# A change to a kernel

A Trainium2 kernel in Tile for eight cores. Each change is traced through the code before it is run; then its result is given, and at the end why.

## The inputs

From the reference program:

~~~python
D_MODEL = 1024
BATCH = 1
SEQ = 1024
DEPTH = 1
N_META = 16
S5_WIDTH = D_MODEL // 2
S5_GROUP = 16
S5_GROUPS = S5_WIDTH // S5_GROUP
S5_STATE = 64
N_HEADS = D_MODEL // 128
HEAD_DIM = 64
V_DIM = 2 * HEAD_DIM
ATTN_WIDTH = N_HEADS * V_DIM
QK_WIDTH = N_HEADS * 2 * HEAD_DIM
REL_BUCKETS = 32
REL_MAX_DIST = 128
Q_BLOCK = 128
D_FF = 4 * D_MODEL
EPS = 1e-6
OFF_U = 0
OFF_Q = OFF_U + S5_WIDTH
OFF_K = OFF_Q + QK_WIDTH
OFF_V = OFF_K + QK_WIDTH
OFF_GS = OFF_V + ATTN_WIDTH
OFF_GA = OFF_GS + D_MODEL
IN_COLS = OFF_GA + D_MODEL
kernel_name = "hybrid_s5_diffattn_gated_encoder"
~~~

The reference program's inputs, by name, type and shape, before any split over the cores:

~~~text
x: bfloat16 [1, 1024, 1024]
meta_tokens: bfloat16 [16, 1024]
rel_bias_table: bfloat16 [32, 8]
norm_mix: bfloat16 [1, 1024]
w_in: bfloat16 [1, 1024, 5632]
s5_lambda_re: bfloat16 [1, 2, 32, 64]
s5_lambda_im: bfloat16 [1, 2, 32, 64]
s5_log_step: bfloat16 [1, 2, 32]
s5_b_re: bfloat16 [1, 2, 32, 64, 16]
s5_b_im: bfloat16 [1, 2, 32, 64, 16]
s5_c_re: bfloat16 [1, 2, 32, 16, 64]
s5_c_im: bfloat16 [1, 2, 32, 16, 64]
s5_d: bfloat16 [1, 512]
w_glu_a: bfloat16 [1, 512, 1024]
w_glu_b: bfloat16 [1, 512, 1024]
q_norm: bfloat16 [1, 64]
k_norm: bfloat16 [1, 64]
lambda_q1: bfloat16 [1, 64]
lambda_k1: bfloat16 [1, 64]
lambda_q2: bfloat16 [1, 64]
lambda_k2: bfloat16 [1, 64]
attn_subln: bfloat16 [1, 128]
w_attn_out: bfloat16 [1, 1024, 1024]
w_o: bfloat16 [1, 1024, 1024]
norm_ff: bfloat16 [1, 1024]
w_ff1: bfloat16 [1, 1024, 4096]
w_ff2: bfloat16 [1, 4096, 1024]
~~~

## The kernel

This version passes the check below. Parts that the changes do not touch are left out, as marked.

~~~python
import math
import numpy as np
import concourse.bass as bass
import concourse.tile as tile
from concourse import mybir
F32 = mybir.dt.float32
BF = mybir.dt.bfloat16
FH = mybir.dt.float16
AF = mybir.ActivationFunctionType
OP = mybir.AluOpType
AX = mybir.AxisListType
GR = [list(range(8))]
EPS = 1e-6
MAGIC = 12582912.0
# ... lines 15 to 20 stand in the diff
        "s5_lambda_re": (None, None, ALL, None),
        "s5_lambda_im": (None, None, ALL, None),
        "s5_log_step": (None, None, ALL),
        "s5_b_re": (None, None, ALL, None, None),
        "s5_b_im": (None, None, ALL, None, None),
        "s5_c_re": (None, None, ALL, None, None),
        "s5_c_im": (None, None, ALL, None, None),
# ... lines 28 to 39 left out
def kernel(tc: tile.TileContext, ins: dict, outs: list) -> None:
    nc = tc.nc
    V, A, G, PE, SP = nc.vector, nc.scalar, nc.gpsimd, nc.tensor, nc.sync
# ... lines 43 to 48 left out
    for ch in range(17):
# ... lines 50 to 53 left out
        for pp in range(128):
            if ok[pp]:
                oh[bk[pp], ch * 128 + pp] = 1.0
# ... lines 57 to 62 left out
    kk = np.broadcast_to(np.arange(NCH, dtype=np.float32)[None], (128, NCH)).copy()
# ... lines 64 to 66 left out
    d_fc = nc.inline_tensor(f32c, name="d_fc")
    frow = nc.dram_tensor("frow_d", [2176], BF)
    pid = nc.partition_id()
    W = ins["w_in"][0].rearrange("(o p) c -> p o c", p=128)
    X = ins["x"][0]
    with tc.sbuf_pool(name="cst", bufs=1) as cst, \
            tc.sbuf_pool(name="ring", bufs=7) as ring, \
# ... lines 74 to 81 stand in the diff
        idb = cst.tile([128, 128], BF, name="idb")
        idh = ck[:, 0:128]
        blk = ck[:, 128:256]
        one = ck[:, 256:384]
        nmix = cst.tile([128, 8], BF, name="nmix")
        nmixf = cst.tile([128, 8], F32, name="nmixf")
        nff = cst.tile([128, 8], BF, name="nff")
        nfff = cst.tile([128, 8], F32, name="nfff")
        hng = cst.tile([128, 8, 128], FH, name="hng")
        hnL = cst.tile([128, 8, 128], FH, name="hnL")
        epst = cst.tile([128, 1], F32, name="epst")
        xo = cst.tile([128, 1024], BF, name="xo")
        oT = cst.tile([128, 8, 128], FH, name="oT")
        oR = cst.tile([128, 8, 128], FH, name="oR")
        yL = cst.tile([64, 8, 128], BF, name="yL")
        yR = cst.tile([64, 8, 128], BF, name="yR")
        yF = cst.tile([128, 4, 128], BF, name="yF")
        sg = cst.tile([128, 2, 8, 128], FH, name="sg")
        NB = 7
        loads = []
        for i in range(4):
            loads.append(([128, 8, 512], W[:, :, 3584 + 512 * i:3584 + 512 * i + 512]))
        loads.append(([128, 4, 1024], ins["w_glu_a"][0].rearrange("(o p) c -> p o c", p=128)))
        loads.append(([128, 4, 1024], ins["w_glu_b"][0].rearrange("(o p) c -> p o c", p=128)))
        for nm, n in (("w_attn_out", 2), ("w_o", 2), ("w_ff1", 8)):
            wv = ins[nm][0].rearrange("(o p) c -> p o c", p=128)
            for i in range(n):
                loads.append(([128, 8, 512], wv[:, :, 512 * i:512 * i + 512]))
        w2v = ins["w_ff2"][0].rearrange("(o p) c -> p o c", p=128)
        for n in range(4):
            for kh in range(2):
                loads.append(([128, 16, 256], w2v[:, 16 * kh:16 * kh + 16, 256 * n:256 * n + 256]))
        chunks = {}
        def load(j, pool=None, dep=None, tag=None):
            shp, src = loads[j]
            if pool is None:
                t = ring.tile(shp, BF, name="ws", tag="ws")
            elif tag:
                t = pool.tile(shp, BF, name=tag, tag=tag)
            else:
                t = pool.tile(shp, BF, name="w2_%d" % j)
            if dep is not None:
                G.tensor_copy(t[0:1, 0, 0:1], dep)
            q = shp[1] // 4
            for b in range(4):
                SP.dma_start(out=t[:, q * b:q * b + q], in_=src[:, q * b:q * b + q])
            chunks[j] = t
        p0c = tc.sbuf_pool(name="p0", bufs=1, side="right")
        p0 = p0c.__enter__()
        with tc.sbuf_pool(name="p1", bufs=1) as p1:
            wraw = p0.tile([128, 8, 448], BF, name="wraw")
            wq = p0.tile([128, 8, 448], FH, name="wq")
            mt = p0.tile([16, 1024], BF, name="mt")
            ohs = p0.tile([32, 17 * 128], FH, name="ohs")
            tab = p0.tile([32, 1], BF, name="tab")
            SP.dma_start(out=xo[:], in_=X[:, :])
            A.dma_start(out=ck[:], in_=d_cpk[:, :])
            A.dma_start(out=nmix[:], in_=ins["norm_mix"][0].rearrange("(o p) -> p o", p=128))
            A.dma_start(out=mt[:], in_=ins["meta_tokens"][:, :])
            SP.dma_start(out=wraw[:, :, 0:64], in_=W[:, :, bass.ds(pid * 64, 64)])
            for j in (1, 0, 2):
                SP.dma_start(out=wraw[:, :, 64 + 128 * j:192 + 128 * j],
                             in_=W[:, :, bass.ds(pid * 128 + 512 + 1024 * j, 128)])
            par = p1.tile([128, 3, 4], BF, name="par")
            fc = p1.tile([128, 4 * NPW + NCH], F32, name="fc")
            Bt = p1.tile([128, 2, 4, 16], BF, name="Bt")
            Ct = p1.tile([16, 2, 4, 128], BF, name="Ct")
            Dt = p1.tile([16, 4], BF, name="Dt")
            for g2 in range(2):
                G.dma_start(out=par[64 * g2:64 * g2 + 64, 2],
                            in_=bass.AP(ins["s5_log_step"], g2, [[0, 64], [2, 4]]))
            for a, nm in enumerate(("s5_lambda_re", "s5_lambda_im")):
                G.dma_start(out=par[:, a], in_=bass.AP(ins[nm], 0, [[1, 128], [128, 4]]))
            G.dma_start(out=fc[:], in_=d_fc[:, :])
            SP.dma_start(out=tab[:], in_=ins["rel_bias_table"][:, :])
            SP.dma_start(out=ohs[:], in_=d_oh[:, :])
            lq = p1.tile([128, 4, 64], BF, name="lq")
            gqk = p1.tile([128, 2], BF, name="gqk")
            for a, nm in enumerate(("q_norm", "k_norm")):
                for t in range(2):
                    SP.dma_start(out=gqk[64 * t:64 * t + 64, a:a + 1], in_=bass.AP(ins[nm], 0, [[1, 64], [1, 1]]))
            for a, nm in enumerate(("lambda_q1", "lambda_k1", "lambda_q2", "lambda_k2")):
                SP.dma_start(out=lq[:, a], in_=bass.AP(ins[nm], 0, [[0, 128], [1, 64]]))
            gsub = p1.tile([128, 1], BF, name="gsub")
            SP.dma_start(out=gsub[:], in_=bass.AP(ins["attn_subln"], 0, [[1, 128], [1, 1]]))
            SP.dma_start(out=nff[:], in_=ins["norm_ff"][0].rearrange("(o p) -> p o", p=128))
            msA = tc.manual_schedule(engines={mybir.EngineType.Activation, mybir.EngineType.PE,
# ... lines 169 to 172 left out
            V.tensor_copy(idb[:], idh)
            V.tensor_copy(nmixf[:], nmix[:])
            hnX = [p0.tile([128, 8, 4, 128], FH, name="hnX%d" % h) for h in range(2)]
            hnM = p0.tile([128, 8, 16], FH, name="hnM")
            def norm(n, src, dst):
                ss = p0.tile([128, 1], F32, name="ss", tag="ss", bufs=2)
                rr = p0.tile([128, 1], F32, name="rr", tag="rr", bufs=2)
                jk = p0.tile([128, 1024], BF, name="junk", tag="junk", bufs=2)
                xr = p0.tile([128, 1024], FH, name="xr", tag="xr", bufs=2)
# ... lines 182 to 198 left out
            def st(shape, dt=F32, nm=None, **kw):
                return p1.tile(shape, dt, name=nm, **kw)
# ... lines 201 to 239 left out
            Ut = p1.tile([128, 4, NCH], BF, name="Ut")
# ... lines 241 to 243 left out
            gsb = p1.tile([128, 1], F32, name="gsb")
            def half(pm, wlo, whi, h, c0=0):
                m = whi - wlo
                for c in range(c0, c0 + len(pm)):
                    for d in range(4):
                        PE.matmul(pm[c - c0][0:m, :], lhsT=wq[:, 4 * h + d, wlo:whi], rhs=hnX[h][:, 4 * c:4 * c + 4, d],
                                  start=(h == 0 and d == 0), stop=(h == 1 and d == 3))
# ... lines 251 to 254 left out
            def rmsM(sq, n, onesm):
                p2 = PT([128, 512])
                PE.matmul(p2[:, 0:n], lhsT=onesm, rhs=sq[:, 0:n], start=True, stop=True)
                return p2
            def rmsB(pm, p2, n, gain, out):
                rs = p0.tile([128, 512], F32, name="rs", tag="xr", bufs=2)
# ... lines 261 to 265 left out
            def bias_rows():
# ... lines 267 to 273 left out
                SP.dma_start(out=Bi[:], in_=bass.AP(frow, 0, [[1, 128], [1, 1936]]))
# ... lines 275 to 279 left out
            Es, Ec = tri[:, 0, :, NPW:], tri[:, 1, :, NPW:]
# ... lines 281 to 283 left out
            Z = st([128, 2, 4, 16, 16], BF, nm="Z")
            WT = st([128, 2, 4, 128], BF, nm="WT")
            r8v = st([128, 4, NCH], nm="r8v")
            Pg = st([64, 4, 240], FH, nm="Pg")
            Rt = st([128, 8, 112], FH, nm="Rt")
            I16 = st([16, 16], nm="I16")
            Df = st([16, 4], nm="Df")
            Hs = st([16, 4, 240], BF, nm="Hs")
            Tt = st([128, 4, 128], BF, nm="Tt")
            w1t = st([128, 4, 9, 16], nm="w1t", tag="Sb", bufs=2)
            w2t = st([128, 4, 9, 16], nm="w2t", tag="Sb", bufs=2)
            z1t = st([128, 4, 9, 16], nm="z1t", tag="tA")
            z2t = st([128, 4, 9, 16], nm="z2t", tag="tA2")
            xx = st([128, 2, 4, NCH], nm="xx", tag="xx")
            tA = st([128, 2, 4, NCH], nm="tA", tag="tA2")
            sS = st([128, 2, 4, NCH], nm="sS", tag="ang")
            SB = st([128, 2, 4, NCH], BF, nm="SB")
            y12 = st([128, 2, 4, 128], nm="y12", tag="tA")
            yo = st([128, 4, 128], FH, nm="yo")
            def s5_const():
                G.memset(Z[:], 0.0)
                G.memset(Pg[:], 0.0)
                G.memset(Rt[:], 0.0)
                G.tensor_copy(Pg[:, :, 112:128], ck[0:64, 0:64].rearrange("p (g c) -> p g c", g=4))
                G.tensor_copy(Rt[:, :, 48:64], idh.rearrange("p (t c) -> p t c", t=8))
                G.tensor_copy(I16[:], ck[0:16, 0:16])
                G.tensor_copy(Df[:], Dt[:])
            def s5_bc():
# ... lines 312 to 325 left out
                V.tensor_tensor(den[:], den[:], t1[:], OP.add)
# ... lines 327 to 330 left out
                V.tensor_tensor(cf[:, 0], cf[:, 0], t2[:], OP.add)
# ... lines 332 to 340 left out
                V.tensor_tensor(Bc[:, 1], b[2][:], b[3][:], OP.add)
            def bw(a, lo, n):
                return pw[:, a, :, lo:lo + n][:, :, :, None].to_broadcast([128, 4, n, 16])
            def bc(t, a, n):
                return t[:, a][:, :, None, :].to_broadcast([128, 4, n, 16])
            def s5_c():
                pc = PT([128, 2, 64], BF)
                for a in range(2):
                    for s in range(4):
                        PE.transpose(pc[:, a, 16 * s:16 * s + 16], Ct[:, a, s], idb[0:16, 0:16])
# ... lines 351 to 353 left out
            def s5_wi():
                x1, x2 = w1t[:, :, 0:8], w2t[:, :, 0:8]
                for a in range(2):
                    V.tensor_tensor(x1, bw(0, 9, 8), bc(Bc, a, 8), OP.mult)
                    V.tensor_tensor(x2, bw(1, 9, 8), bc(Bc, 1 - a, 8), OP.mult)
                    V.tensor_tensor(Wi[:, a], x1, x2, OP.subtract if a == 0 else OP.add)
            def s5_z():
                for a in range(2):
                    G.tensor_tensor(z1t[:], bw(0, 0, 9), bc(Cs, a, 9), OP.mult)
                    G.tensor_tensor(z2t[:], bw(1, 0, 9), bc(Cs, 1 - a, 9), OP.mult)
                    for dr in range(2):
                        zlo = 7 - 7 * dr
                        G.tensor_tensor(Z[:, a, 2 * dr:2 * dr + 2, zlo:zlo + 9], z1t[:, 2 * dr:2 * dr + 2],
                                        z2t[:, 2 * dr:2 * dr + 2], OP.add if a == 0 else OP.subtract)
                G.tensor_copy(r8v[:], r8[:, :, None].to_broadcast([128, 4, NCH]))
                G.memset(r8v[:, :, 0:1], 0.0)
            def s5_wt():
                for a in range(2):
                    pw_ = PT([128, 4, 128], BF)
                    for s in range(4):
# ... lines 374 to 396 stand in the diff
                for h in range(2):
                    pU = PM([128, 2, 256])
                    pU = pU[:].rearrange("p a b -> p (a b)")
                    for g in range(2 * h, 2 * h + 2):
                        o = pU[:, NCH * (g % 2):NCH * (g % 2) + NCH]
                        for t in range(8):
                            PE.matmul(o, lhsT=Pg[:, g, (7 - t) * 16:(7 - t) * 16 + 128], rhs=uT[:, t::8],
# ... lines 404 to 426 stand in the diff
                f4 = lambda t: t.rearrange("p s k -> p (s k)")
                for a in range(2):
                    V.tensor_tensor_scan(f4(sS[:, a]), f4(r8v[:]), f4(xx[:, a]), 0.0, OP.mult, OP.add)
                G.tensor_tensor(xx[:, 0], sS[:, 0], Ec, OP.mult)
                G.tensor_tensor(xx[:, 1], sS[:, 0], Es, OP.mult)
                G.tensor_tensor(tA[:, 0], sS[:, 1], Es, OP.mult)
                G.tensor_tensor(tA[:, 1], sS[:, 1], Ec, OP.mult)
                G.tensor_tensor(SB[:, 0], xx[:, 0], tA[:, 0], OP.subtract)
# ... lines 435 to 445 stand in the diff
                            s = gp + 2 * dr
                            for a in range(2):
                                zl = Z[64 * g2:64 * g2 + 64, a, s, 8 - 8 * dr:16 - 8 * dr].rearrange("p t c -> p (t c)")
                                n += 1
                                if dr == 0:
                                    PE.matmul(o, lhsT=zl, rhs=SB[64 * g2:64 * g2 + 64, a, s, 1:129],
                                              start=False, stop=False)
# ... lines 453 to 487 stand in the diff
            norm(128, xo[:], hnL)
            with tc.collective(replica_groups=GR, shared_outs=[hnX[0][:], hnX[1][:]], sems=2) as cc:
                inc = [cc.remote_dma_broadcast_einops(hnX[h][:], hnL[:, 4 * h:4 * h + 4], remote_sem=cc.sems[h],
                                                      repeat="R p a f -> S p R a f") for h in range(2)]
                A.activation(out=dtm[:], in_=par[:, 2], func=AF.Exp)
                for a, nm in enumerate(("s5_b_re", "s5_b_im")):
                    G.dma_start(out=Bt[:, a], in_=bass.AP(ins[nm], 0, [[16, 128], [2048, 4], [1, 16]]))
                for a, nm in enumerate(("s5_c_re", "s5_c_im")):
                    G.dma_start(out=Ct[:, a].rearrange("c s (g p) -> c (s g) p", g=2),
                                in_=bass.AP(ins[nm], 0, [[64, 16], [1024, 8], [1, 64]]))
                G.dma_start(out=Dt[:], in_=bass.AP(ins["s5_d"], 0, [[1, 16], [16, 4]]))
# ... lines 499 to 507 left out
            G.tensor_tensor(hng[:], hnL[:], nmixf[:, :, None].to_broadcast([128, 8, 128]), OP.mult)
            for j in range(NB):
                load(j, dep=hnX[1][0:1, 0, 0, 0:1])
# ... lines 511 to 513 left out
            V.tensor_scalar(gsb[:], gsub[:], 0.8, None, OP.mult)
            pmm = PT([128, 512])
            for wlo, whi, co in ((0, 64, 0), (192, 320, 16)):
                for d in range(8):
                    PE.matmul(pmm[0:whi - wlo, co:co + 16], lhsT=wq[:, d, wlo:whi], rhs=hnM[:, d],
                              start=(d == 0), stop=(d == 7))
            pvm = PT([128, 512])
            for d in range(8):
                PE.matmul(pvm[0:16, 0:128], lhsT=hnM[:, d], rhs=wq[:, d, 320:448], start=(d == 0), stop=(d == 7))
            A.activation(out=uT[:, 0:16], in_=pmm[0:64, 0:16], func=AF.Copy)
            A.activation(out=vs[0:16, 8], in_=pvm[0:16, 0:128], func=AF.Copy)
            sqm = rmsA(pmm[:, 16:32], 16, blk)
            s5_bc()
            pk = PS([128, 2, 512])
            pq = PS([128, 2, 512])
# ... lines 529 to 539 stand in the diff
            sk = [rmsA(pk2[c], 512, blk) for c in range(2)]
            half([pq2[0]], 64, 192, 1)
            mk = [rmsM(sk[c], 512, blk) for c in range(2)]
            half([pq2[1]], 64, 192, 1, 1)
            for c in range(2):
                rmsB(pk2[c], mk[c], 512, gk1, kT[:, 16 + 512 * c:528 + 512 * c])
            sq_, mq = [None] * 2, [None] * 2
            for c in range(2):
                sq_[c] = rmsA(pq2[c], 512, blk)
            for c in range(2):
                half([pu2[c]], 0, 64, 1, c)
                mq[c] = rmsM(sq_[c], 512, blk)
            for c in range(2):
                rmsB(pq2[c], mq[c], 512, gq, qT[:, 512 - 512 * c:1024 - 512 * c][:, ::-1])
            for c in range(2):
                A.activation(out=uT[:, 16 + 512 * c:528 + 512 * c], in_=pu2[c][0:64, :], func=AF.Copy)
            def vproj(h):
                pv = PT([128, 4, 128])
                for i in range(4 * h, 4 * h + 4):
                    for d in range(8):
                        PE.matmul(pv[:, i - 4 * h], lhsT=hnX[d // 4][:, i, d % 4], rhs=wq[:, d, 320:448],
                                  start=(d == 0), stop=(d == 7))
                A.activation(out=vs[:, 4 * h:4 * h + 4], in_=pv[:], func=AF.Copy)
            vproj(0)
            ld = p1.tile([128, 2], F32, name="ld")
            lj = p1.tile([128, 64], F32, name="lj")
            nlam = p1.tile([128, 1], F32, name="nlam")
            for a in range(2):
                V.tensor_tensor_reduce(out=lj[:], in0=lq[:, 2 * a], in1=lq[:, 2 * a + 1], scale=1.0, scalar=0.0,
                                       op0=OP.mult, op1=OP.add, accum_out=ld[:, a:a + 1])
            A.activation(out=ld[:], in_=ld[:], func=AF.Exp)
            V.tensor_tensor(nlam[:], ld[:, 1:2], ld[:, 0:1], OP.subtract)
            V.tensor_scalar(nlam[:], nlam[:], 0.2, None, OP.subtract)
            SM = p1.tile([128, 2, 8, 16], F32, name="SM")
            MM = p1.tile([128, 2, 8], F32, name="MM")
            for t in range(2):
                pm_ = PT([128, 8, 16])
                for i in range(8):
                    PE.matmul(pm_[:, 7 - i], lhsT=qrev(t, i),
                              rhs=kT[64 * t:64 * t + 64, 0:16], start=True, stop=True)
                V.scalar_tensor_tensor(SM[:, t], pm_[:], -1.0,
# ... lines 581 to 597 stand in the diff
                return fin
            st_ = [dict(e=[None, None], dg=[None, None]) for _ in range(8)]
            def score(i):
                q = st_[i]
                q["pS"] = [PS([128, 1024]) for _ in range(2)]
                for c in range(2):
                    for t in range(2):
                        PE.matmul(q["pS"][t][:, 512 * c:512 * c + 512], lhsT=qrev(t, i),
                                  rhs=kT[64 * t:64 * t + 64, 16 + 512 * c:528 + 512 * c], start=True, stop=True)
                q["rc"] = p1.tile([128, 2], F32, name="rc", tag="rc", bufs=3)
                q["Sb"], q["mn"] = [], []
                for t in range(2):
# ... lines 610 to 621 stand in the diff
                s = p1.tile([128, 1], F32, name="s", tag="s", bufs=4)
                A.activation(out=e[:], in_=q["Sb"][t][:], func=AF.Exp, scale=-1.0, bias=q["mn"][t][:], accum_out=s[:])
                q["e"][t] = e
                q["s%d" % t] = s
            def diag(i, t):
# ... lines 627 to 636 stand in the diff
                def wtr(o, c0, n):
                    for t in range(2):
                        PE.matmul(o, lhsT=q["e"][t][:, c0:c0 + n], rhs=q["dg"][t][:], start=(t == 0), stop=(t == 1))
                q["mb"] = po
                wtr(po[0:16, 2], 1024, 16)
                q["pt"] = []
                for h in range(2):
                    pt = PT([128, 4, 128])
                    for kt in range(4):
                        wtr(pt[:, kt], 512 * h + 128 * kt, 128)
                    q["pt"].append(pt)
            def evac(i):
                q = st_[i]
                wT = p1.tile([128, 9, 128], FH, name="wT", tag="wT", bufs=1)
                q["wT"] = wT
                A.activation(out=wT[0:16, 8], in_=q["mb"][0:16, 2], func=AF.Copy)
                A.activation(out=wT[:, 0:4], in_=q["pt"][0][:], func=AF.Copy)
                if i % 2 == 0:
                    A.activation(out=wT[:, 4:8], in_=q["pt"][1][:], func=AF.Copy)
            def evac2(i):
                q = st_[i]
                if i % 2:
                    V.tensor_copy(q["wT"][:, 4:8], q["pt"][1][:])
            def pvm_(i, po):
                q = st_[i]
                q["po"] = po
                for kt in range(9):
                    n = 128 if kt < 8 else 16
                    PE.matmul(po[:, 0], lhsT=vs[0:n, kt], rhs=q["wT"][0:n, kt], start=(kt == 0), stop=(kt == 8))
            def subA(i):
                q = st_[i]
                sq = p1.tile([128, 128], BF, name="sqo", tag="sqo", bufs=2)
                A.activation(out=sq[:], in_=q["po"][:, 0], func=AF.Square)
                q["sq"] = sq
# ... lines 671 to 690 stand in the diff
                    ringBc = tc.sbuf_pool(name="ringB", bufs=6, side="right", reuse_waits="tile")
# ... lines 692 to 726 stand in the diff
                if j == 2:
                    s5_scan()
                if j == 5:
                    s5_y()
# ... lines 731 to 800 stand in the diff
            V.tensor_scalar(ss2[:], ss2[:], 1.0 / 1024, EPS, OP.mult, OP.add)
            V.reciprocal(ss2[:], ss2[:])
            load(25, ringB, tag="wb")
            fT = p2.tile([128, 32, 128], BF, name="fT")
            for c in range(8):
                pF = PM([128, 4, 128])
                for m in range(4):
                    for d in range(8):
                        PE.matmul(pF[:, m], lhsT=chunks[10 + c][:, d, 128 * m:128 * m + 128], rhs=h2g[:, d],
                                  start=(d == 0), stop=(d == 7))
# ... lines 811 to 829 stand in the diff
~~~

## The check

Each version is built for the chip and then run in the instruction-level simulator with its race detector on. The run must end, and the outputs must be finite and agree with the reference within bounds. A version can fail by a data race, a semaphore race, a deadlock, NaN or inf, wrong values, a read of memory that it has not written, or a refusal by the build. The simulator fills memory that was never written with NaN and refuses most reads of bytes that still belong to an earlier tile. Tile gives a tile its slot at its first write; tiles of one tag take their slots in the order in which the code first writes them, while other ready work may be reordered; a deadlock over slots is found when the kernel is built. The race detector takes semaphore waits and drains, with what follows from them, as order. Queue order serves between TensorE's matmuls and transposes, except in the row-tile case below; on another engine it does not order a compute instruction's write after an earlier compute instruction's read, whatever the distance. It also counts as data races, when nothing orders them, two engines on one PSUM bank and 32-partition quadrant, reads included; two matmuls from different row tiles of one tiling mode into one bank and quadrant; and two Pool instructions in which different Q7 cores both read or both write the same 16 partitions, the cores being counted from each operand's start partition. A wait on an engine's compute instruction covers its earlier compute instructions. Most reads of SBUF or PSUM bytes last written under another tensor's name are refused, padding included.

## Change 1, to the kernel above

~~~diff
--- before.py
+++ after.py
@@ -15,6 +15,7 @@
 NPOS = 1040
 NCH = 130
 NPW = 19
+GC = 0.044715 * 1.5957691216057308
 ALL = ("core_a", "core_b", "hbm")
 def input_shard_spec():
     return {
@@ -74,8 +75,12 @@
             tc.psum_pool(name="ps", bufs=2) as ps:
         def PT(shape, dt=F32):
             return ps.tile(shape, dt, name="tr", tag="tr")
-        def PM(shape, dt=F32):
-            return ps.tile(shape, dt, name="mm", tag="mm")
+        pmc = [0]
+        def PM(shape, dt=F32, k=None):
+            if k is None:
+                k = pmc[0] % 2
+                pmc[0] += 1
+            return ps.tile(shape, dt, name="mm", tag="mm%d" % k, bufs=1)
         def PS(shape, dt=F32):
             return ps.tile(shape, dt, name="S", tag="S")
         ck = cst.tile([128, 384], FH, name="ck")
@@ -374,23 +379,25 @@
                         PE.transpose(pw_[:, s], Wi[:, a, s].rearrange("p t c -> p (t c)"), idb[:])
                     V.tensor_copy(WT[:, a], pw_[:])
             def s5_h():
-                ph = PS([128, 2, 512])
+                ph = [PM([128, 512]) for _ in range(2)]
                 for gp in range(2):
                     for g2 in range(2):
                         n = 0
                         for dr in range(2):
                             for a in range(2):
                                 s = gp + 2 * dr
-                                PE.matmul(ph[0:16, g2, 240 * gp:240 * gp + 240],
+                                PE.matmul(ph[g2][0:16, 240 * gp:240 * gp + 240],
                                           lhsT=Bc[64 * g2:64 * g2 + 64, a, s, :],
                                           rhs=Z[64 * g2:64 * g2 + 64, a, s, dr:dr + 15].rearrange("p t c -> p (t c)"),
                                           start=(n == 0), stop=(n == 3))
                                 n += 1
-                V.tensor_copy(Hs[:].rearrange("p (a b) h -> p a b h", b=2),
-                              ph[0:16, :, 0:480].rearrange("p b (a h) -> p a b h", a=2))
+                for g2 in range(2):
+                    A.activation(out=Hs[:].rearrange("p (a b) h -> p b a h", b=2)[:, g2],
+                                 in_=ph[g2][0:16, 0:480].rearrange("p (a h) -> p a h", a=2), func=AF.Copy)
                 for g in range(4):
                     V.scalar_tensor_tensor(Hs[:, g, 112:128], I16[:], Df[:, g:g + 1],
-                                           ph[0:16, g % 2, 240 * (g // 2) + 112:240 * (g // 2) + 128], OP.mult, OP.add)
+                                           ph[g % 2][0:16, 240 * (g // 2) + 112:240 * (g // 2) + 128],
+                                           OP.mult, OP.add)
                 for t in range(8):
                     G.dma_start(out=Tt[16 * t:16 * t + 16], in_=Hs[:, :, (7 - t) * 16:(7 - t) * 16 + 128])
             def s5_u():
@@ -404,23 +411,22 @@
                                       start=(t == 0), stop=(t == 7))
                     V.tensor_copy(Ut[:, 2 * h:2 * h + 2], pU[:, 0:2 * NCH].rearrange("p (g k) -> p g k", g=2))
             def s5_b():
-                pbs = []
-                for a in range(2):
-                    pb = PS([128, 2, 512])
-                    for gp in range(2):
-                        for dr in range(2):
+                v4 = lambda t, dr: t.rearrange("p (d g) k -> p d g k", d=2)[:, dr]
+                for dr in range(2):
+                    pbs = []
+                    for a in range(2):
+                        pb = PM([128, 512])
+                        for gp in range(2):
                             for g2 in range(2):
                                 rhs = Ut[:, 2 * gp + g2, :] if dr == 0 else Ut[:, 2 * gp + g2, ::-1]
-                                PE.matmul(pb[64 * g2:64 * g2 + 64, dr, gp * NCH:gp * NCH + NCH],
+                                PE.matmul(pb[64 * g2:64 * g2 + 64, gp * NCH:gp * NCH + NCH],
                                           lhsT=WT[:, a, gp + 2 * dr, 64 * g2:64 * g2 + 64], rhs=rhs,
                                           start=True, stop=True)
-                    pbs.append(pb[:, :, 0:2 * NCH].rearrange("p d (g k) -> p d g k", g=2))
-                E4 = [t.rearrange("p (d g) k -> p d g k", d=2) for t in (Ec, Es)]
-                v4 = lambda t: t.rearrange("p (d g) k -> p d g k", d=2)
-                V.tensor_tensor(v4(xx[:, 0]), pbs[0], E4[0], OP.mult)
-                V.tensor_tensor(v4(tA[:, 1]), pbs[0], E4[1], OP.mult)
-                V.tensor_tensor(v4(tA[:, 0]), pbs[1], E4[1], OP.mult)
-                V.tensor_tensor(v4(xx[:, 1]), pbs[1], E4[0], OP.mult)
+                        pbs.append(pb[:, 0:2 * NCH].rearrange("p (g k) -> p g k", g=2))
+                    V.tensor_tensor(v4(xx[:, 0], dr), pbs[0], v4(Ec, dr), OP.mult)
+                    V.tensor_tensor(v4(tA[:, 1], dr), pbs[0], v4(Es, dr), OP.mult)
+                    V.tensor_tensor(v4(tA[:, 0], dr), pbs[1], v4(Es, dr), OP.mult)
+                    V.tensor_tensor(v4(xx[:, 1], dr), pbs[1], v4(Ec, dr), OP.mult)
                 G.tensor_tensor(xx[:, 0], xx[:, 0], tA[:, 0], OP.add)
                 G.tensor_tensor(xx[:, 1], xx[:, 1], tA[:, 1], OP.subtract)
             def s5_scan():
@@ -435,11 +441,11 @@
                 G.tensor_tensor(SB[:, 1], xx[:, 1], tA[:, 1], OP.add)
             y1, y2 = y12[:, 0], y12[:, 1]
             def s5_y():
-                py = PS([128, 2, 512])
+                py = PM([128, 4, 128], k=1)
                 for gp in range(2):
                     for g2 in range(2):
                         g = 2 * gp + g2
-                        o = py[:, g2, 128 * gp:128 * gp + 128]
+                        o = py[:, g]
                         PE.matmul(o, lhsT=Tt[:, g], rhs=Ut[:, g, 2:130], start=True, stop=False)
                         n = 0
                         for dr in range(2):
@@ -453,35 +459,33 @@
                                 else:
                                     PE.matmul(o[:, 0:127], lhsT=zl, rhs=SB[64 * g2:64 * g2 + 64, a, s, 126::-1],
                                               start=False, stop=(n == 4))
-                yv = py[:, :, 0:256].rearrange("p b (a k) -> p a b k", a=2)
-                y4 = lambda t: t.rearrange("p (a b) k -> p a b k", b=2)
-                V.tensor_copy(y4(y1), yv)
-                G.tensor_tensor(y2, y1, y1, OP.mult)
-                G.tensor_scalar(y2, y2, 0.044715 * 1.5957691216057308, 1.5957691216057308, OP.mult, OP.add)
-                G.tensor_tensor(y2, y2, y1, OP.mult)
-                G.tensor_scalar(y2, y2, -40.0, None, OP.max)
+                A.activation(out=y2, in_=py[:], func=AF.Square)
+                V.tensor_copy(y1, py[:])
+                V.scalar_tensor_tensor(y2, y2, 1.0 / 0.044715, y1, OP.add, OP.mult)
+                V.tensor_scalar(y2, y2, -40.0 / GC, None, OP.max)
             def s5_gelu():
-                A.activation(out=y2, in_=y2, func=AF.Exp, scale=-1.0)
+                A.activation(out=y2, in_=y2, func=AF.Exp, scale=-GC)
                 A.activation(out=y2, in_=y2, func=AF.Ln, bias=1.0)
                 A.activation(out=y2, in_=y2, func=AF.Exp, scale=-1.0)
                 G.tensor_tensor(yo[:], y1, y2, OP.mult)
             def s5_place():
-                pl = PS([128, 8, 128])
-                for t in range(8):
-                    for g in range(4):
-                        PE.matmul(pl[0:64, t], lhsT=Rt[:, t, (3 - g) * 16:(3 - g) * 16 + 64], rhs=yo[:, g],
-                                  start=(g == 0), stop=(g == 3))
                 for h in range(2):
+                    pl = PM([128, 4, 128], k=1)
+                    for t in range(4):
+                        for g in range(4):
+                            PE.matmul(pl[0:64, t], lhsT=Rt[:, 4 * h + t, (3 - g) * 16:(3 - g) * 16 + 64],
+                                      rhs=yo[:, g], start=(g == 0), stop=(g == 3))
                     o = yL[:].rearrange("p s (k t) -> p t (s k)", t=8)[:, 4 * h:4 * h + 4]
                     if h == 0:
-                        V.tensor_copy(o, pl[0:64, 4 * h:4 * h + 4])
+                        V.tensor_copy(o, pl[0:64])
                     else:
-                        A.activation(out=o, in_=pl[0:64, 4 * h:4 * h + 4], func=AF.Copy)
+                        A.activation(out=o, in_=pl[0:64], func=AF.Copy)
             def s5_a2a():
                 with tc.collective(replica_groups=GR, shared_outs=[yR[:]], sems=1) as cc:
                     inc = cc.remote_dma_broadcast_einops(yR[:], yL[:], remote_sem=cc.sems[0],
                                                          rearrange="R p S f -> S p R f")
                     cc.wait_inc(cc.sems[0], inc, acquire=[yR[:]])
+            def s5_yf():
                 for h in range(2):
                     V.tensor_copy(yF[64 * h:64 * h + 64], yR[:].rearrange("p (r h) f -> p r h f", h=2)[:, :, h])
             Bi = p1.tile([128, 1936], BF, name="Bi")
@@ -529,11 +533,11 @@
             pu2 = [PM([128, 512]) for _ in range(2)]
             pk2, pq2 = [[t[:, c] for c in range(2)] for t in (pk, pq)]
             half(pk2, 192, 320, 0)
+            half(pq2, 64, 192, 0)
+            half(pu2, 0, 64, 0)
             p2m = rmsM(sqm, 16, blk)
             rmsB(pmm[:, 16:32], p2m, 16, gk1, kT[:, 0:16])
-            half(pq2, 64, 192, 0)
             s5_c()
-            half(pu2, 0, 64, 0)
             s5_wi()
             s5_z()
             half(pk2, 192, 320, 1)
@@ -581,17 +585,19 @@
                                        Bi[:, 0:1024].rearrange("p (i m) -> p i m", m=128)[:, :, 0:16],
                                        OP.mult, OP.subtract)
             V.tensor_reduce(MM[:], SM[:], AX.X, OP.min)
-            def gate(c):
+            def gate(x):
+                c, mh = x // 2, x % 2
                 w = chunks[c]
-                pg = PM([128, 4, 128])
-                for m in range(4):
+                pg = PM([128, 2, 128], k=1)
+                for m in range(2):
                     for d in range(8):
-                        PE.matmul(pg[:, m], lhsT=w[:, d, 128 * m:128 * m + 128], rhs=hng[:, d],
+                        PE.matmul(pg[:, m], lhsT=w[:, d, 256 * mh + 128 * m:256 * mh + 128 * m + 128], rhs=hng[:, d],
                                   start=(d == 0), stop=(d == 7))
-                load(c + 13)
+                if mh:
+                    load(c + 13)
                 def fin():
-                    o = sg[:, c // 2, 4 * (c % 2):4 * (c % 2) + 4]
-                    if c % 2:
+                    o = sg[:, c // 2, 4 * (c % 2) + 2 * mh:4 * (c % 2) + 2 * mh + 2]
+                    if x % 2:
                         V.tensor_copy(o, pg[:])
                     else:
                         A.activation(out=o, in_=pg[:], func=AF.Copy)
@@ -610,12 +616,12 @@
                     Sb = p1.tile([128, NPOS], F32, name="Sb", tag="Sb", bufs=2)
                     q["Sb"].append(Sb)
                     q["mn"].append(p1.tile([128, 1], F32, name="mn", tag="mn", bufs=4))
-                    G.tensor_copy(Sb[:, 1024:], SM[:, t, 7 - i])
             def ttr(i, t):
                 q = st_[i]
                 V.tensor_tensor_reduce(out=q["Sb"][t][:, 0:1024], in0=q["pS"][t][:],
                                        in1=Bi[:, 912 - 128 * i:912 - 128 * i + 1024], scale=-1.0,
                                        scalar=MM[:, t, 7 - i:8 - i], op0=OP.add, op1=OP.min, accum_out=q["mn"][t][:])
+                V.tensor_copy(q["Sb"][t][:, 1024:], SM[:, t, 7 - i])
             def expo(i, t):
                 q = st_[i]
                 e = p1.tile([128, NPOS], FH, name="e", tag="ex", bufs=4)
@@ -627,10 +633,11 @@
                 q = st_[i]
                 rc = q["rc"]
                 V.reciprocal(rc[:, t:t + 1], q["s%d" % t][:])
+                d_ = p1.tile([128, 128], FH, name="dg", tag="dg", bufs=4)
                 if t == 1:
-                    V.tensor_scalar(rc[:, 1:2], rc[:, 1:2], nlam[:], None, OP.mult)
-                d_ = p1.tile([128, 128], FH, name="dg", tag="dg", bufs=4)
-                V.tensor_scalar(d_[:], idh, rc[:, t:t + 1], None, OP.mult)
+                    V.tensor_scalar(d_[:], idh, rc[:, t:t + 1], nlam[:], OP.mult, OP.mult)
+                else:
+                    V.tensor_scalar(d_[:], idh, rc[:, t:t + 1], None, OP.mult)
                 q["dg"][t] = d_
             def wtr_all(i, po):
                 q = st_[i]
@@ -671,20 +678,23 @@
             def subM(i):
                 q = st_[i]
                 PE.matmul(q["po"][:, 1], lhsT=one, rhs=q["sq"][:], start=True, stop=True)
-            def subB(i):
+            def subL(i):
                 q = st_[i]
                 rs = p1.tile([128, 128], F32, name="rso", tag="rso", bufs=2)
                 A.activation(out=rs[:], in_=q["po"][:, 1], func=AF.Ln, bias=epst[:])
                 A.activation(out=rs[:], in_=rs[:], func=AF.Exp, scale=-0.5)
-                V.scalar_tensor_tensor(oT[:, i, ::-1], q["po"][:, 0], gsb[:], rs[:], OP.mult, OP.mult)
-            for j in range(10):
+                q["rs"] = rs
+            def subB(i):
+                q = st_[i]
+                V.scalar_tensor_tensor(oT[:, i, ::-1], q["po"][:, 0], gsb[:], q["rs"][:], OP.mult, OP.mult)
+            gates = {2: [0], 3: [1], 4: [2], 5: [3], 6: [4], 8: [5, 6], 9: [7]}
+            for j in range(11):
                 if j < 8:
                     score(j)
+                if 2 <= j <= 9:
+                    evac(j - 2)
+                if j < 8:
                     ttr(j, 0)
-                if 1 <= j <= 8:
-                    diag(j - 1, 1)
-                if j < 8:
-                    ttr(j, 1)
                 if j == 0:
                     vproj(1)
                     p0c.__exit__(None, None, None)
@@ -692,35 +702,40 @@
                     ringB = ringBc.__enter__()
                     for cj in range(7, 13):
                         load(cj, ringB, tag="wb")
-                    s5_u()
-                    s5_wt()
-                fin = None
-                if 2 <= j <= 5:
-                    fin = gate(j - 2)
-                po = None
-                if j >= 2:
-                    evac(j - 2)
+                if 1 <= j <= 8:
+                    diag(j - 1, 1)
+                if 2 <= j <= 9:
                     evac2(j - 2)
-                if 1 <= j:
-                    po = PM([128, 4, 128])
-                if j >= 2:
-                    pvm_(j - 2, po)
+                if j >= 3:
+                    subB(j - 3)
                 if j < 8:
                     expo(j, 0)
-                    diag(j, 0)
-                if j >= 2:
+                fins = [gate(x) for x in gates.get(j, [])[:1]]
+                if j == 7:
+                    s5_place()
+                po = None
+                if 1 <= j <= 9:
+                    po = PM([128, 4, 128], k=0)
+                if 2 <= j <= 9:
+                    pvm_(j - 2, po)
                     subA(j - 2)
                 if 1 <= j <= 8:
                     wtr_all(j - 1, po)
-                if j >= 2:
+                if 2 <= j <= 9:
                     subM(j - 2)
                 if j < 8:
+                    ttr(j, 1)
                     expo(j, 1)
-                if j >= 2:
-                    subB(j - 2)
-                if fin:
-                    fin()
+                    diag(j, 0)
+                if 2 <= j <= 9:
+                    subL(j - 2)
+                for f in fins:
+                    f()
+                for x in gates.get(j, [])[1:]:
+                    gate(x)()
                 if j == 0:
+                    s5_u()
+                    s5_wt()
                     s5_h()
                 if j == 1:
                     s5_b()
@@ -731,70 +746,71 @@
                 if j == 6:
                     s5_gelu()
                 if j == 7:
-                    s5_place()
                     s5_a2a()
+                if j == 8:
+                    s5_yf()
         with tc.collective(replica_groups=GR, shared_outs=[oR[:]], sems=1) as cc:
             inc = cc.remote_dma_broadcast_einops(oR[:], oT[:], remote_sem=cc.sems[0], rearrange="R p S f -> S p R f")
             cc.wait_inc(cc.sems[0], inc, acquire=[oR[:]])
         with tc.sbuf_pool(name="p2", bufs=1, reuse_waits="tile") as p2:
             m2 = p2.tile([128, 8, 128], F32, name="m2")
             Mt = p2.tile([128, 8, 128], BF, name="Mt")
+            sb = p2.tile([128, 8, 128], F32, name="sb")
+            pB, pA = PS([128, 8, 128]), PS([128, 8, 128])
+            for w, pp in ((chunks[5], pB), (chunks[4], pA)):
+                for m in range(8):
+                    for r in range(4):
+                        PE.matmul(pp[:, m], lhsT=w[:, r, 128 * m:128 * m + 128], rhs=yF[:, r],
+                                  start=(r == 0), stop=(r == 3))
+            for half in range(2):
+                sl = slice(4 * half, 4 * half + 4)
+                A.activation(out=sb[:, sl], in_=pB[:, sl], func=AF.Tanh, scale=0.5)
+                V.scalar_tensor_tensor(m2[:, sl], sb[:, sl], 1.0, pA[:, sl], OP.add, OP.mult)
+            for h in range(2):
+                A.activation(out=sg[:, h], in_=sg[:, h], func=AF.Tanh, scale=0.5)
+            for half in range(2):
+                sl = slice(4 * half, 4 * half + 4)
+                V.scalar_tensor_tensor(m2[:, sl], sg[:, 0, sl], 1.0, m2[:, sl], OP.add, OP.mult)
             for j in range(17, 21):
                 load(j, p2, dep=oR[0:1, 0, 0:1])
-            for h in range(2):
-                A.activation(out=sg[:, h], in_=sg[:, h], func=AF.Tanh, scale=0.5)
-            sb = p2.tile([128, 8, 128], F32, name="sb")
-            for half in range(2):
-                pB = PM([128, 4, 128])
-                for m in range(4):
-                    for r in range(4):
-                        PE.matmul(pB[:, m], lhsT=chunks[5][:, r, 512 * half + 128 * m:512 * half + 128 * m + 128],
-                                  rhs=yF[:, r], start=(r == 0), stop=(r == 3))
-                e = sb[:, 4 * half:4 * half + 4]
-                A.activation(out=e, in_=pB[:], func=AF.Tanh, scale=0.5)
-                V.tensor_scalar(e, e, 0.25, 0.25, OP.mult, OP.add)
-                V.scalar_tensor_tensor(e, sg[:, 0, 4 * half:4 * half + 4], 1.0, e, OP.add, OP.mult)
-            for half in range(2):
-                pA = PM([128, 4, 128])
-                for m in range(4):
-                    for r in range(4):
-                        PE.matmul(pA[:, m], lhsT=chunks[4][:, r, 512 * half + 128 * m:512 * half + 128 * m + 128],
-                                  rhs=yF[:, r], start=(r == 0), stop=(r == 3))
-                V.tensor_tensor(m2[:, 4 * half:4 * half + 4], pA[:], sb[:, 4 * half:4 * half + 4], OP.mult)
             load(21)
             load(22)
             for half in range(2):
-                pA = PM([128, 4, 128])
+                pY = PM([128, 4, 128])
                 for m in range(4):
                     for r in range(8):
-                        PE.matmul(pA[:, m], lhsT=chunks[6 + half][:, r, 128 * m:128 * m + 128],
+                        PE.matmul(pY[:, m], lhsT=chunks[6 + half][:, r, 128 * m:128 * m + 128],
                                   rhs=oR[:, r], start=(r == 0), stop=(r == 7))
                 sl = slice(4 * half, 4 * half + 4)
                 e = sb[:, sl]
-                V.scalar_tensor_tensor(e, sg[:, 1, sl], 1.0, pA[:], OP.add, OP.mult)
-                V.scalar_tensor_tensor(Mt[:, sl], e, 0.5, m2[:, sl], OP.mult, OP.add)
+                V.scalar_tensor_tensor(e, sg[:, 1, sl], 1.0, pY[:], OP.add, OP.mult)
+                V.scalar_tensor_tensor(Mt[:, sl], e, 2.0, m2[:, sl], OP.mult, OP.add)
             load(23)
             load(24, ringB, tag="wb")
             h2 = p2.tile([128, 1024], F32, name="h2")
             h2b = p2.tile([128, 1024], BF, name="h2b")
             pH = PS([128, 1024])
-            for n in range(2):
-                for r in range(8):
+            for n, lo in ((0, 0), (1, 0), (0, 4), (1, 4)):
+                for r in range(lo, lo + 4):
                     PE.matmul(pH[:, 512 * n:512 * n + 512], lhsT=Mt[:, r], rhs=chunks[8 + n][:, r],
                               start=(r == 0), stop=(r == 7))
-                V.tensor_tensor(h2b[:, 512 * n:512 * n + 512], pH[:, 512 * n:512 * n + 512],
-                                xo[:, 512 * n:512 * n + 512], OP.add)
-                V.tensor_tensor(h2[:, 512 * n:512 * n + 512], pH[:, 512 * n:512 * n + 512],
-                                xo[:, 512 * n:512 * n + 512], OP.add)
             h2g = p2.tile([128, 8, 128], BF, name="h2g")
             V.tensor_copy(nfff[:], nff[:])
-            ptb = PT([128, 8, 128], BF)
-            for d in range(8):
-                PE.transpose(ptb[:, d], h2b[:, 128 * d:128 * d + 128], idb[:])
-                if d % 2 == 0:
-                    V.tensor_scalar(h2g[:, d], ptb[:, d], nfff[:, d:d + 1], None, OP.mult)
-                else:
-                    A.activation(out=h2g[:, d], in_=ptb[:, d], func=AF.Copy, scale=nfff[:, d:d + 1])
+            for n in range(2):
+                cs = slice(512 * n, 512 * n + 512)
+                V.scalar_tensor_tensor(h2b[:, cs], pH[:, cs], 0.25, xo[:, cs], OP.mult, OP.add)
+                ptb = PT([128, 4, 128], BF)
+                for d in range(4):
+                    PE.transpose(ptb[:, d], h2b[:, 512 * n + 128 * d:512 * n + 128 * d + 128], idb[:])
+                for d in range(4):
+                    g = 4 * n + d
+                    if n == 1 and d < 2:
+                        V.tensor_scalar(h2g[:, g], ptb[:, d], nfff[:, g:g + 1], None, OP.mult)
+                    else:
+                        A.activation(out=h2g[:, g], in_=ptb[:, d], func=AF.Copy, scale=nfff[:, g:g + 1])
+            for n in range(2):
+                cs = slice(512 * n, 512 * n + 512)
+                V.scalar_tensor_tensor(h2[:, cs], pH[:, cs], 0.25, xo[:, cs], OP.mult, OP.add)
             ss2 = p2.tile([128, 1], F32, name="ss2")
             jk2 = p2.tile([128, 1024], BF, name="jk2")
             A.activation(out=jk2[:], in_=h2[:], func=AF.Square, accum_out=ss2[:])
@@ -811,19 +827,21 @@
                 rl = p2.tile([128, 4, 128], BF, name="rl", tag="rl", bufs=2)
                 A.activation(out=rl[:], in_=pF[:], func=AF.Relu)
                 V.tensor_tensor(fT[:, 4 * c:4 * c + 4], rl[:], rl[:], OP.mult)
-            og = [p2.tile([128, 8, 256], BF, name="og%d" % n) for n in range(4)]
-            for n in range(4):
+            pieces = [(0, 256), (256, 256), (512, 256), (768, 128), (896, 128)]
+            og = [p2.tile([128, 8, w], BF, name="og%d" % c) for c, w in pieces]
+            for n, (c, w) in enumerate(pieces):
                 pO = PM([128, 256])
                 for k in range(32):
-                    PE.matmul(pO[:], lhsT=fT[:, k], rhs=chunks[18 + 2 * n + k // 16][:, k % 16],
+                    PE.matmul(pO[:, 0:w], lhsT=fT[:, k],
+                              rhs=chunks[18 + 2 * (c // 256) + k // 16][:, k % 16, c % 256:c % 256 + w],
                               start=(k == 0), stop=(k == 31))
-                ob = p2.tile([128, 256], BF, name="ob", tag="ob", bufs=2)
-                V.scalar_tensor_tensor(ob[:], pO[:], ss2[:], h2[:, 256 * n:256 * n + 256], OP.mult, OP.add)
+                ob = p2.tile([128, w], BF, name="ob%d" % n)
+                V.scalar_tensor_tensor(ob[:], pO[:, 0:w], ss2[:], h2[:, c:c + w], OP.mult, OP.add)
                 with tc.collective(replica_groups=GR, shared_outs=[og[n][:]], sems=1) as cc:
                     inc = cc.remote_dma_broadcast_einops(og[n][:], ob[:], remote_sem=cc.sems[0],
                                                          repeat="R p f -> S p R f")
                     cc.wait_inc(cc.sems[0], inc, acquire=[og[n][:]])
-                SP.dma_start(out=outs[0][0].rearrange("(r p) c -> p r c", p=128)[:, :, 256 * n:256 * n + 256],
+                SP.dma_start(out=outs[0][0].rearrange("(r p) c -> p r c", p=128)[:, :, c:c + w],
                              in_=og[n][:])
         msA.__exit__(None, None, None)
         ringBc.__exit__(None, None, None)
~~~

### Trace

1. Hunks in order.
   - GC is a new constant.
   - PM becomes tags mm0 and mm1, bufs=1 each, with an optional fixed k.
   - s5_h: ph becomes two mm tiles, and ACT now evacuates.
   - s5_b: loops over dr, four mm tiles.
   - s5_y: py is one bank on mm1; the GELU polynomial is rescaled.
   - s5_place: two mm1 tiles. s5_yf is split off s5_a2a.
   - The half calls for pq2 and pu2 move up.
   - gate covers half a chunk on mm1, with a later load(c+13).
   - The Sb tail copy moves from G to V. diag uses two pointer scalars.
   - subB splits into subL and subB. The j loop runs to 11 and is reordered.
   - p2: GLU on two PS tiles, m2 scaled by 4, pH by 0.25, ptb in two tiles.
   - Output: five pieces, five ob tiles, five collectives.

2. PSUM space. tr is 2 banks, S is 2 × 2 banks, mm0 and mm1 are 1 each: 8 of 8. All mm shapes are at most 2 KiB. It fits.

3. Can s5_h put two row tiles into one bank? Its lhsT is `Bc[64 * g2:64 * g2 + 64, ...]` and its output `ph[g2][0:16, ...]`, a separate tile per g2. Columns 0..479 fit one bank, and the gp=0 group ends before gp=1 starts. The ACT view "p b a h"[:, g2] is [16,2,240], like the input. The V overwrite of columns 112:128 comes after on the same tile, so Tile orders it.

4. s5_b at j=1. From the printed calls, pu2, s5_u and s5_h made six default PM calls, so, if the lines left out make none, the first pb takes mm0. The slot then belongs to po(1), written by wtr_all(0, po) and read by evac(0), which stands at j=2, after s5_b. Is that a deadlock?
   - PE waits at pb for `A.activation(out=wT[0:16, 8], in_=q["mb"][0:16, 2]`.
   - ACT before that holds expo(1,0) and expo(1,1), which need V's ttr(1,0) and ttr(1,1). Those need score(1), which is earlier on PE.
   - evac(0) also needs pt from wtr_all(0), earlier on PE; i=0 is even, so V is not needed. po(1) has no other reader: pvm_ and subM are absent at j=1.
   - ACT therefore reaches evac(0) without s5_b, the slot frees, and PE goes on.

   An odd parity only swaps which pb waits. Here the wait is a stall and no cycle. The dr=1 pair waits on V's four reads of dr=0, which stand before it.

5. Indices of s5_b: s = gp + 2*dr, and v4 splits "(d g)" and takes dr, giving [128,2,130] against pb columns 0..259. Outputs at 64*g2 are column tiles with 128-row lhsT. No row tiles differ.

6. Trips of po on mm0.
   - j=2: pvm_(0), subA, wtr_all(1), subM(0), subL(0).
   - j=3: evac(1) reads `mb`, subB(0) reads `po[:, 0]`, and only then pvm_(1) writes po(3).
   - j=9: no wtr_all; po gets pvm_(7). j=10: subB(7).

   Every release precedes the next first write on its own queue. subB(j-3) reads q["rs"] of the previous trip; rso has 2 slots.

7. Trips on mm1. j=5: gate(3), its fin, then s5_y. j=7: s5_place's two tiles, the second waiting for V's copy of the first, which waits only on earlier PE work and on yo (j=6). j=8: gate(5), fin, gate(6) and its fin at once. j=9: gate(7). No reader lies behind its successor.

8. pt, wT and Sb. evac(j-2) and evac2(j-2) come before wtr_all(j-1), which takes both tr slots. wT has one slot, released by pvm_ in the same trip. Sb is first written by ttr, its columns 1024:1040 by the V copy of SM; expo reads all 1040, both parts written. ttr(j,1) now stands behind PE's wtr_all in the text, but waits on score(j), not on wtr_all.

9. s5_y row tiles. `o = py[:, g]` now puts g2=0 and g2=1 in one bank on all quadrants, while the Z matmuls use lhsT partitions 0-63 and 64-127. The old layout gave each g2 a bank. The Trainium skill (PSUM) says two TensorE writes from different row tiles of one tiling mode into one bank and quadrant collide. Sequence:
   - g=0: Tt[:, 0] with 128 rows, then four 64-row matmuls at row 0.
   - g=1: Tt[:, 1] with 128 rows, then four at row 64.
   - g=2: Tt, four at row 0. g=3: Tt, four at row 64.

   So every change of row tile has a full-height matmul between, which is another tiling mode and touches both row halves. The check takes queue order between TensorE instructions except across row tiles, and what follows from an order counts. Row 0 before Tt and Tt before row 64 gives an order. The Trainium skill does not say outright that a mode change separates them, so this stays a risk, though the likelier reading is ordered.

10. GELU: (y² + 1/0.044715)·y times GC is 1.5958y + 0.07135y³. The clamp -40/GC under scale=-GC gives exp(40), finite. ACT Square and V copy share py's bank; Tile serialises them.

11. half reorder: pq2 and pu2 h=0 go to their own banks and use hnX[0] like pk2. Nothing else starts a group there before h=1.

12. Gates: x=0..7 are each listed once; sg columns 4(c%2)+2mh, two wide, cover all. load(13..16) follow x=1,3,5,7, after the chunk's last read.

13. diag: rc and nlam are both F32 pointer scalars, legal on V.

14. s5_yf reads yR after the acquiring wait. Pieces: c=896 uses chunks 24 and 25, columns 128:256. og and ob widths agree.

15. m2 = 4·sig·sig·A and Mt = 2·(2·sig·Y) + m2, all times 4, undone by 0.25. pB is first, then pA; pH takes pB's slot after tanh. pH's interleaved groups lie in different banks. Each ptb gets its four transposes before the readers.

16. Space in bytes: ring 57344, ringB 49152, printed cst about 20640. p2 is m2 4096, Mt 2048, sb 4096, four w2 32768, h2 4096, h2b and h2g 4096, jk2 and ss2 2080, fT 8192, rl 2048, og 16384, ob 2048: 81952. The sum is 209088 against about 212,800. The growth is 1024. Unprinted cst tiles are unknown.

17. Weighing: no certain fault was found. The forecast is a pass. The riskiest access is the Z matmuls of both row halves into one py bank, closed by `PE.matmul(o, lhsT=Tt[:, g], rhs=Ut[:, g, 2:130], start=True, stop=False)` between them; if that does not count as order, a data race would come first.

Verdict before the run: it passes the check (chance of passing: 66 in 100).

### Result

The version failed with a data race.

~~~text
concourse.bass_interp.WorkerRaceCondition: Worker process crashed during simulation: 1 (exit code 1), 2 (exit code 1), 3 (exit code 1), 4 (exit code 1), 5 (exit code 1), 6 (exit code 1), 7 (exit code 1), 8 (exit code 1)
Worker 1 raised bass_rust.PsumBankConflict: PSUM bank conflict (core 0): PE WRITE(mm_1233) and the earlier PE WRITE(mm_1233) both use PSUM bank 7, partitions 0-31, and nothing orders them: the earlier instruction is PE instruction #986 and engine PE is only synchronized with PE instructions through #938. PSUM collision: two Tensor Engine matmuls from different row tiles (stationary operands at SBUF partitions 0 and 64, tiling mode 64x128) write the same PSUM bank quadrant (partitions 0-127 and 0-127) without ordering. The PE array runs different row tiles of one tiling mode concurrently; on tr [cut]
Prior Instruction I-1238 :  PE Matmult out=[dt.float32@mm_1233_set:[[512, 128], [1, 127]]] in=[dt.bfloat16@SB_217_set+906:[[1040, 64], [-1, 127]], dt.bfloat16@Z_201_set+1536:[[2048, 64], [1, 128]]] start_tensor_calc=False stop_tensor_calc=True tile_size=(64, 128) tile_position=(0, 0) ldweights=False  layer=timed_kernel
Current Instruction I-1240 :  PE Matmult out=[dt.float32@mm_1233_set+128:[[512, 128], [1, 128]]] in=[dt.bfloat16@SB_217_set+66561:[[1040, 64], [1, 128]], dt.bfloat16@Z_201_set+131200:[[2048, 64], [1, 128]]] start_tensor_calc=False stop_tensor_calc=False tile_size=(64, 128) tile_position=(64, 0) ldweights=False  layer=timed_kernel
Prior Instruction Traceback:
File "kernel.py", line 745, in kernel
s5_y()
File "kernel.py", line 460, in s5_y
PE.matmul(o[:, 0:127], lhsT=zl, rhs=SB[64 * g2:64 * g2 + 64, a, s, 126::-1],
~~~

## Trying a fix

Step 9 found it: I-1238 at row 0 ends g=0, I-1240 at row 64 belongs to g=1, both in mm_1233, bank 7. The Tt matmul between gives no order. Each row tile needs its own `PM` tile; with PSUM full, two in turn on mm1.

~~~diff
--- before.py
+++ after.py
@@ -442,9 +442,10 @@
             y1, y2 = y12[:, 0], y12[:, 1]
             def s5_y():
-                py = PM([128, 4, 128], k=1)
-                for gp in range(2):
-                    for g2 in range(2):
+                yv = lambda t: t.rearrange("p (a b) k -> p b a k", b=2)
+                for g2 in range(2):
+                    py = PM([128, 2, 128], k=1)
+                    for gp in range(2):
                         g = 2 * gp + g2
-                        o = py[:, g]
+                        o = py[:, gp]
                         PE.matmul(o, lhsT=Tt[:, g], rhs=Ut[:, g, 2:130], start=True, stop=False)
                         n = 0
@@ -460,6 +461,6 @@
                                     PE.matmul(o[:, 0:127], lhsT=zl, rhs=SB[64 * g2:64 * g2 + 64, a, s, 126::-1],
                                               start=False, stop=(n == 4))
-                A.activation(out=y2, in_=py[:], func=AF.Square)
-                V.tensor_copy(y1, py[:])
+                    A.activation(out=yv(y2)[:, g2], in_=py[:], func=AF.Square)
+                    V.tensor_copy(yv(y1)[:, g2], py[:])
                 V.scalar_tensor_tensor(y2, y2, 1.0 / 0.044715, y1, OP.add, OP.mult)
                 V.tensor_scalar(y2, y2, -40.0 / GC, None, OP.max)
~~~

The second `py` first writes mm1 after the Square and the V copy of the first, which wait for its row-0 matmuls, so row 64 is ordered. Both readers stand behind work that needs only earlier PE instructions, so no cycle arises. PSUM stays at 8 banks and SBUF is unchanged. `s5_h`, `score` and the SM tiles already keep row halves apart. The remaining risk is a later fault in the unsimulated tail. Chance of passing: 83 in 100.

The patched version passed the check.

The run confirms that two successive mm1 tiles remove the race and that the rest passes the check; the patched version was not run on a chip. The patch cures the fault by putting semaphore waits between the two row tiles. It keeps the mm1 layout and gives up issuing all four groups before `py` is read: PE now waits at the second tile for the Square and the copy of the first. No other printed place needs mending.

## Why change 1 failed

The deciding rule is in the check's text: TensorE queue order serves except across row tiles, so two queue links through the `Tt` matmul do not add up to an order. A semaphore wait or a drain would. Before the change, `py[:, g2, 128 * gp:128 * gp + 128]` gave each row tile a bank of its own.

Whether a chip is harmed is unclear. The Trainium skill (PSUM) measures collisions between different row tiles of one tiling mode; these two have a full-height matmul between them.

The trace in hindsight. Step 9 found the exact place and the exact pair of row tiles, then closed it wrongly: "Row 0 before Tt and Tt before row 64 gives an order." It assumed that two queue-order links through a matmul of another tiling mode chain into an order across row tiles. The check grants "what follows" only to semaphore waits and drains. Tt, Ut, Z and SB were needed earlier in the loop, and `py` is not read until the loop ends, so nothing there forces a new wait.

Step 17 repeats the error by naming that Tt matmul as the closing line, though it rightly names the fault that would come first. The recounted figures hold: 81952 and 209088 bytes in step 16. The rest of the change passed the check in the patched version.

To carry over. When a change puts matmuls from different row tiles of one tiling mode into one PSUM bank and 32-partition quadrant, look for an order between the row tiles that comes from a semaphore wait or a drain. A full-height matmul between them in the queue does not count as order for this check.
